# A change to a kernel

A Trainium2 kernel in raw Bass. Each change is traced through the code before it is run; then its result is given, and at the end why.

## The inputs

From the reference program:

~~~python
D_MODEL = 1024
BATCH = 1
SEQ = 256
DEPTH = 1
D_MIX = D_MODEL
RWKV_WIDTH = D_MIX // 2
RWKV_HEAD_DIM = 64
RWKV_HEADS = RWKV_WIDTH // RWKV_HEAD_DIM
DECAY_LORA = 64
ICLR_LORA = 64
GATE_LORA = 128
GLA_V_WIDTH = D_MIX - RWKV_WIDTH
GLA_HEADS = 4
GLA_DV = GLA_V_WIDTH // GLA_HEADS
GLA_DK = GLA_DV // 2
GLA_K_WIDTH = GLA_HEADS * GLA_DK
GLA_GATE_LORA = 16
GLA_TAU = 16.0
GLA_CHUNK = 16
N_GROUPS = 4
EXPERTS_PER_GROUP = 8
N_EXPERTS = N_GROUPS * EXPERTS_PER_GROUP
TOP_K = 2
D_EXPERT = 512
MOE_BLOCK = 128
RMS_EPS = 1e-6
RWKV_GN_EPS = 64e-5
RWKV_SPLITS = (RWKV_WIDTH, RWKV_WIDTH, RWKV_WIDTH, DECAY_LORA, DECAY_LORA, ICLR_LORA, ICLR_LORA, GATE_LORA)
GLA_SPLITS = (GLA_K_WIDTH, GLA_K_WIDTH, GLA_V_WIDTH, GLA_GATE_LORA, GLA_GATE_LORA, GLA_V_WIDTH)
RWKV_COLS = sum(RWKV_SPLITS)
D_IN_PROJ = RWKV_COLS + sum(GLA_SPLITS)
DEPTH_2 = 2
GRID_W = 64
CTX_LEN = 256
HEAD_DIM = 64
A_HEADS = 8
A_KV_HEADS = 2
A_GROUP = A_HEADS // A_KV_HEADS
B_HEADS = 4
C_GROUPS = 4
def setup_inputs(seed=0):
    out = dict(first_inputs(seed))
    for name, value in second_inputs(seed + 1).items():
        if name != "x":
            out[name + "_2"] = value
    return out
def setup_inputs(seed=0):
    import zlib
    import numpy as np
    out = dict(_drawn_inputs(seed))
    spreads = {}
    factors = {'rw_w2_f': 2.878,
     'rw_w2_b': 5.372,
     'rw_a0_b': 3.223,
     'rw_k_k': 2.775,
     'rw_ln_b': 8.0,
     'moe_b_coarse': 5.755,
     'moe_b_fine': 4.007,
     'norm_g_2': 2.901,
     'qk_g_2': 8.0,
     'diff_lam_2': 5.869,
     'diff_subln_g_2': 6.459}
    for name, (base, spread) in spreads.items():
        noise = np.random.default_rng([zlib.crc32(name.encode()), seed]).standard_normal(out[name].shape)
        drawn = base * np.exp(spread * noise) if base else spread * noise
        out[name] = jnp.asarray(drawn.astype(out[name].dtype))
    for name, factor in factors.items():
        out[name] = (out[name] * factor).astype(out[name].dtype)
    return out
~~~

## The kernel

This version passes the check below. Parts that the changes do not touch are left out, as marked.

~~~python
from contextlib import ExitStack
import math
import numpy as np
import concourse.bass as bass
from concourse import mybir
F32 = mybir.dt.float32
F32R = mybir.dt.float32r
BF16 = mybir.dt.bfloat16
U16 = mybir.dt.uint16
I32 = mybir.dt.int32
ACT = mybir.ActivationFunctionType
ALU = mybir.AluOpType
# ... lines 13 to 15 left out
KT = D // P
TX = 256
T2 = 2 * TX
# ... lines 19 to 22 left out
EPG = 8
NE = NG * EPG
DE = 512
DFF = 2816
NMOD = 9
RMS_EPS = 1e-6
GN_EPS = 64e-5
KAPPA = math.exp(-0.5)
TAU = 16.0
SLAB = 2048
NSLOT = 9
RCOL = 64
NXTRA = 1
FB = 256
FT = FB // P
S_WIN = 0
N_WIN = 14
# ... lines 40 to 47 stand in the diff
NOVF = (2 * TX - 1) // (CAP + 1)
NB = NE + NOVF
PERIOD = 8
OV_AT = (1, 4, 7)
MAIN_AT = (0, 2, 3, 5, 6)
NPER = NOVF // len(OV_AT)
GB = 8
NGR = -(-NB // GB)
E_SLABS = 6
N_EXP = NE * E_SLABS
B_FFN = DFF // FB
N_MOE = NB * E_SLABS
S_LAYER = S_MOE + N_MOE
SKEW = N_MOE % (NSLOT + NXTRA)
CTX_FIRST = 5
L_FFN0 = 0
L_WIN = 3 * B_FFN
# ... lines 65 to 72 left out
    return 2 + 5 * (n - 4) if n >= 4 else 0
def merge_half(h):
    return L_MERGE + 4 * h + (h > 1)
V_BRANCH = [merge_half(h) + 3 for h in range(6)]
VIRTUAL = sorted(V_BRANCH + [V_SRC, V_OUT, V_OUT + 1])
DRAM_LAYER = S_MOE + N_EXP
D_MERGE = L_MERGE
D_WOUT = D_MERGE + 18
D_FFN1 = D_WOUT + 4
D_LAYER = D_FFN1 + 3 * B_FFN
N_DRAM = DRAM_LAYER + 2 * D_LAYER
N_ATT = 33
SMALL = [("ln1", 8), ("mu", 15), ("w0", 8), ("a0", 8), ("kk", 4), ("ka", 4), ("rk", 4), ("lnw", 4),
         ("lnb", 4), ("gb", 4), ("gn", 4), ("ln2", 8), ("lnf", 8), ("rb", 36), ("ng", 48), ("qkg", 8),
         ("sub", 2), ("lam", 8), ("bada", 144), ("c", 16), ("eps", 3),
         ("erow", 31), ("eblk", 62)]
MIXP = [("router", 288), ("w2", 512), ("a2", 512), ("g2", 512), ("gw2", 256)]
ATTC = [("cs", 1024), ("c128", 128), ("s128", 128), ("cos", 256), ("sin", 256)]
KEEPC = [("ident", 128), ("o1024", 128), ("o128", 128), ("bo64", 128), ("rot", 128)]
MASKC = [("mask4", 1024), ("level", 1792), ("reset", 1024)]
# ... lines 93 to 99 stand in the diff
        out[name] = (at, n)
        at += n
    return out, at
def build(nc, slabs, xT, ctxT, small, mixp, attc, keepc, maskc, out):
    SM, NSM = places(SMALL)
    MP, NMP = places(MIXP)
    CA, NCA = places(ATTC)
    CK, NCK = places(KEEPC)
    CM, NCM = places(MASKC)
    ctx = ExitStack()
    with ctx:
        def sb(name, n):
            return ctx.enter_context(nc.sbuf_tensor(name, [P, n], F32))
        ring_at = -(-nc.sbuf_base // 32) * 32
        ring = sb("ring", NSLOT * SLAB)
        keep = sb("keep", NCK)
        par = sb("par", NSM)
# ... lines 117 to 124 left out
        rs = sb("rs", T2)
        RSR = rs[:, 0:RCOL]
        YVR, GSR = rs[0:32, 0:RCOL], rs[0:16, RCOL:2 * RCOL]
        tiny = sb("tiny", 100)
        wk_at = -(-nc.sbuf_base // 32) * 32
        wk = sb("wk", 18464)
# ... lines 131 to 156 left out
        bank = [ctx.enter_context(nc.psum_tensor(f"bank{i}", [P, 512], F32)) for i in range(8)]
# ... lines 158 to 166 left out
        AC = v3(ac_, 0, KT, T2)
        MOD = v4(mods, 0, 2, 72, 2)
        IDENT = keep[:, CK["ident"][0]:CK["ident"][0] + P]
        O1024 = keep[:, CK["o1024"][0]:CK["o1024"][0] + P]
# ... lines 171 to 173 left out
        def pc(name, i=0, n=1):
            o = SM[name][0] + i
            return par[:, o:o + n]
# ... lines 177 to 194 left out
        W_KDS = W_Y + 1024
        KDS = v3(wk, W_KDS, 4, TX)
        W_TAIL = W_KDS + 1024
        W1 = wk[:, W_TAIL:W_TAIL + 512]
        SA = wk[:, W_TAIL + 512:W_TAIL + 1024]
        ST = v3(wk, W_TAIL + 1024, 4, HD)
        BTK = wk[:, W_TAIL + 1280:W_TAIL + 1792]
        KHK = wk[:, W_TAIL + 1792:W_TAIL + 2304]
# ... lines 203 to 228 left out
        VG = v3(wk, W_TAIL, 2, 512)
        KGT = v4(wk, W_TAIL + 1024, 2, 2, P)
        STG = v4(wk, W_TAIL + 1536, 2, 2, P)
# ... lines 232 to 241 left out
        COMB = v3(rs, 0, 2, NE)
# ... lines 243 to 257 left out
        PB = v3(rs, 64, 2, GB * NGR)
        RH = v4(rs, 160, 2, GB * NGR, 2)
        OVE = rs[:, 352:352 + NOVF].bitcast(I32)
        OVN = rs[:, 368:369].bitcast(I32)
# ... lines 262 to 301 left out
        ACR = v3(over("acr", ac_at, 0, KT * T2), 0, KT, T2)
        PR = [[ac_[:, 1024 * q + 512 * m:1024 * q + 512 * m + 512] for m in range(2)] for q in range(2)]
        PTR = [[v3(ac_, 2048 + 1024 * q + 512 * m, 4, P) for m in range(2)] for q in range(2)]
        GS = [QK[:, 4, :], wk[:, 15360:15872]]
        GTMP = [wk[:, 8704:9216], wk[:, 17920:18432]]
        ca = {n: cst[:, o:o + k] for n, (o, k) in CA.items()}
        CS = ca["cs"].rearrange("p (a b) -> p a b", a=2)
        AMOD = v3(tiny, 16, 8, 2)
        GMOD = v3(tiny, 32, 8, 2)
        NM = tiny[:, 48:52]
        RSUM = tiny[:, 52:56]
        RREC = tiny[:, 56:60]
        LAMV = tiny[:, 60:64]
        LAME = tiny[:, 64:66]
        NLAM = tiny[:, 66:67]
        SUBS = tiny[:, 68:69]
        SEL32 = tiny[:, 16:48]
# ... lines 319 to 325 stand in the diff
            return sems[name]
        for name in (
            "consts xin ctxin attin sq ss sd hs hn xr slab_used proj projc shifted lin lora sig vtr vtrc cpre exps "
            "prep kk kks kk2 kkq kkd ktr ktrc mat matc w1 w1c sa sac yb ybc stp stc "
            "gu_ gu2 gln gpre gexp gprep gtr gtrc gmat gmatc gst gstc go goc ym ymc ysq yv yvd ybon ybc2 yg gsq gss "
            "gssd gsil mixr wo silc adm adr adt modc lam lamd lame lg rout2 gg uu sl fm fh av dd ad whi wlo hh hl "
            "qp qs qss qsd qn qr qd vt vtc f1 f1c f2 f2c sc nmx ex pn tr trc pv pvc ysq2 yss ysd ybd gp pj gsg gt wo2 "
            "xj dve_step act_step outd selb ones io tk tkh tkl ovf mo csz sel32").split():
            sems[name] = ctx.enter_context(nc.semaphore("s_" + name))
        for g in range(2):
            for name in ("ao", "x1", "x1c", "tb", "tu"):
                sems[f"{name}{g}"] = ctx.enter_context(nc.semaphore(f"s_{name}{g}"))
        reused = {"csq": ("w1", 4), "css": ("ktr", 2), "csd": ("ktrc", 2), "chs": ("w1c", 4), "chn": ("sa", 4),
                  "chh": ("sac", 4), "chl": ("yb", 4), "cgg": ("ybc", 4), "cuu": ("lora", 4), "csl": ("sig", 2),
                  "cfm": ("cpre", 2), "cfh": ("exps", 2), "cav": ("prep", 2), "cdd": ("stp", 2), "cad": ("stc", 2), "rx": ("kk", 1), "rxe": ("kks", 1), "posd": ("kkq", 1),
                  "s4": ("ao0", 24), "st": ("ao1", 24), "gi": ("x10", 28), "xe": ("x11", 28), "tki": ("tb0", 24),
                  "tke": ("tb1", 24), "gd": ("tu0", 28), "ge": ("tu1", 28), "pr": ("x1c0", 24), "yd": ("x1c1", 24),
# ... lines 343 to 352 left out
        def slot(n):
            if n < S_MOE:
                return n % NSLOT, n // NSLOT
            if n < S_LAYER:
                s, turn = (n - S_MOE) % (NSLOT + NXTRA), (n - S_MOE) // (NSLOT + NXTRA)
                return s, turn + (S_MOE // NSLOT if s < NSLOT else 0)
            s = (n - S_LAYER + SKEW) % NSLOT
            before = [m for m in range(S_LAYER, n) if (m - n) % NSLOT == 0 and (m - S_LAYER) % N_LAYER not in VIRTUAL]
            return s, S_MOE // NSLOT + N_MOE // (NSLOT + NXTRA) + (s < SKEW) + len(before)
        def slab(n):
            s = slot(n)[0]
            return ring[:, s * SLAB:(s + 1) * SLAB] if s < NSLOT else xtra
# ... lines 365 to 371 left out
        def slab_wait(eng, n, i=None, turns=0):
            s, turn = slot(n)
            value = 16 * (turn + 1)
            eng.wait_ge(ld[s], value if i is None else i * (16 * turns) + value)
# ... lines 376 to 479 left out
        def _(sp):
            sp.dma_start(xt_[:, :].rearrange("p (k t) -> p k t", k=KT)[:, :, 0:TX], xT).then_inc(sem("xin"), 16)
            for n in range(NSLOT):
                if n == 2:
                    sp.wait_ge(sem("consts"), 64)
                sp.dma_start(slab(n), slabs[n]).then_inc(ld[n], 16)
            with sp.Fori(0, S_MOE // NSLOT - 1) as i:
                for j in range(NSLOT):
                    sp.wait_ge(sem("slab_used"), i * NSLOT + (j + 1))
                    sp.dma_start(slab(j), slabs[bass.ds(i * NSLOT + (NSLOT + j), 1)].rearrange("a p n -> (a p) n")
                                 ).then_inc(ld[j], 16)
            def slot_free(n):
                k = n - S_MOE
# ... lines 493 to 498 left out
            def expert_load(b, n, j):
                slot_free(n)
                e, over_ = block_of(b)
                if not over_:
                    sp.dma_start(slab(n), slabs[S_MOE + E_SLABS * e + j]).then_inc(ld[slot(n)[0]], 16)
                else:
                    src = slabs[bass.ds(over_e[e] * E_SLABS + (S_MOE + j), 1)].rearrange("a p n -> (a p) n")
                    sp.dma_start(slab(n), src, cond=over_n > e).then_inc(ld[slot(n)[0]], 16)
# ... lines 507 to 515 left out
            for b in range(NB + 1):
# ... lines 517 to 519 left out
                if b < NB:
# ... lines 521 to 523 left out
                    for j in range(4):
                        if j == 2 and b in UNIT_AT:
                            unit_load(UNIT_AT[b])
                        expert_load(b, S_MOE + gu_slab(b, j), j)
                if b:
                    for j in range(2):
                        expert_load(b - 1, S_MOE + dn_slab(b - 1, j), 4 + j)
            at = DRAM_LAYER
            for n in range(S_LAYER, NSLABS):
# ... lines 533 to 535 left out
                sp.dma_start(slab(n), slabs[at]).then_inc(ld[slot(n)[0]], 16)
# ... lines 537 to 542 left out
        def _(pool):
# ... lines 544 to 548 left out
            for n in range(N_SPL):
                slab_wait(pool, S_WIN + n)
                pool.wait_ge(sem("whi"), n + 1)
                pool.tensor_tensor(wlo_of(S_WIN + n), slab(S_WIN + n), ww[n % 3][:, :].bitcast(F32), ALU.subtract
# ... lines 553 to 602 left out
            for l in range(2):
                for i in range(13):
# ... lines 605 to 607 left out
                    slab_wait(pool, n)
                    pool.wait_ge(sem("aw"), count("aw", N_ATT * l + i + 1))
                    pool.tensor_tensor(wlo_of(n), slab(n), att_whi(l, i).bitcast(F32), ALU.subtract
# ... lines 611 to 615 left out
        def _(pe):
            owed = [0]
            def used(n):
                owed[0] += n
            def group(o, pairs, signal=None, ready=None):
                last = None
                for k, (a, b) in enumerate(pairs):
                    if ready is not None:
                        name, base = ready
                        if k * KT % len(pairs) == 0:
                            pe.wait_ge(sem(name), base + k * KT // len(pairs) + 1)
                    last = pe.matmul(o, a, b, start=k == 0, stop=k == len(pairs) - 1)
                    if k == 0 and owed[0] and len(pairs) > 1:
                        last.then_inc(sem("slab_used"), owed[0])
                        owed[0] = 0
                if signal is not None:
                    last.then_inc(sem(signal), 1)
            def norm(n, T):
                for j in range(KT):
                    pe.wait_ge(sem("sq"), KT * n + j + 1)
                    mm = pe.matmul(bank[7][:, 0:T], O1024, AC[:, j, 0:T], start=j == 0, stop=j == KT - 1)
                mm.then_inc(sem("ss"), 1)
            def root_rows(n, T):
                rows = T // RCOL
                tiles = (3, 4, 0, 5, 6, 7) if n == 4 else (0, 6, 7)
                for j in tiles:
                    if j:
                        pe.wait_ge(sem("sq"), KT * n + j + 1)
                    else:
                        pe.wait_ge(sem("sacc"), count("sacc", added(n)))
                    for c in range(rows):
                        mm = pe.matmul(bank[3][0:rows, 0:RCOL], pc("erow", 15 - c, rows), HT[:, j, c * RCOL:(c + 1) * RCOL],
                                       start=j == tiles[0] and c == 0, stop=j == 7 and c == rows - 1)
                        if owed[0]:
                            mm.then_inc(sem("slab_used"), owed[0])
                            owed[0] = 0
                mm.then_inc(sem("ss"), 1)
                pe.wait_ge(sem("rrow"), count("rrow", n - 3))
                for c in range(rows):
                    mm = pe.matmul(bank[4][:, c * RCOL:(c + 1) * RCOL], IDENT[0:rows, c:c + 1].to_broadcast([rows, P]),
                                   RSR[0:rows, :], start=c == 0, stop=c == rows - 1)
                mm.then_inc(sem("rsb"), 1)
            def w8(n, half):
                s = slab(n).rearrange("p (k c) -> p k c", k=KT)
                return [s[:, k, half * P:(half + 1) * P] for k in range(KT)]
            ada_n = [0]
            def ada_t(g):
                pe.wait_ge(sem("adr"), g + 1)
                for h in range(2):
                    t = pe.matmul(bank[6 + g % 2][:, 256 + 32 * h:288 + 32 * h],
                                  SROW[:, h * P:(h + 1) * P], SEL32, start=True, stop=True)
                t.then_inc(sem("adt"), 1)
            def ada(k):
                for _ in range(k):
                    n = ada_n[0]
                    g, i = divmod(n, ADA_G)
# ... lines 672 to 682 stand in the diff
                                       start=i == 0 and k < 4, stop=last and k >= 4)
                        if k == 0 and owed[0]:
                            mm.then_inc(sem("slab_used"), owed[0])
                            owed[0] = 0
                    if last:
                        mm.then_inc(sem("adm"), 1)
# ... lines 689 to 696 stand in the diff
            def lora(d, b0):
                lo = 64 * d
                for kind, (wname, tile) in enumerate((("w2", 12), ("a2", 13))):
                    for j in range(4):
                        mm = pe.matmul(b3(b0 + 2 * kind + j // 2, 2)[:, j % 2, :],
                                       mp(wname)[lo:lo + 64, j * P:(j + 1) * P],
                                       p_tile(tile)[lo:lo + 64, :], start=True, stop=True)
                    mm.then_inc(sem("lora"), 1)
            for n in range(N_WIN):
                if n < N_SPL:
                    pe.wait_ge(sem("wlo"), n + 1)
                else:
                    slab_wait(pe, S_WIN + n)
                wait_at(pe, sem("projc"), n - 3)
                hi = ww[n % 3][:, :].rearrange("p (k c) -> p k c", k=KT)
                lo = wlo_of(S_WIN + n).rearrange("p (k c) -> p k c", k=KT)
                for half in range(2):
# ... lines 714 to 747 left out
            for d in range(2):
                if d:
                    pe.wait_ge(sem("ybc"), 2)
                    lora(1, 0)
                    ada(ADA_PREP)
# ... lines 753 to 760 left out
                for step in range(2):
# ... lines 762 to 774 left out
                    ada(ADA_MAT)
# ... lines 776 to 778 left out
                    for lv in range(7):
# ... lines 780 to 809 left out
                        if lv:
                            ada(1)
# ... lines 812 to 864 left out
            ada(ADA_GLA)
# ... lines 866 to 888 left out
            ada(ADA_GMAT)
# ... lines 890 to 908 left out
            mm.then_inc(sem("ym"), 1)
            pe.wait_ge(sem("ysq"), 1)
            for r in range(16):
                mm = pe.matmul(bank[2][0:32, 0:RCOL], pc("eblk", 30 - 2 * r, 32),
                               SQM[:, r // 4, r % 4 * RCOL:(r % 4 + 1) * RCOL], start=r == 0, stop=r == 15)
            mm.then_inc(sem("yv"), 1)
            pe.wait_ge(sem("ybon"), 1)
            for j in range(4):
                mm = pe.matmul(b3(j // 2, 2)[:, j % 2, :], BO64, TB[:, j, :], start=True, stop=True)
            mm.then_inc(sem("ybc2"), 1)
            for j in range(4):
                mm = pe.matmul(b3(4 + j // 2, 2)[:, j % 2, :], mp("g2")[:, j * P:(j + 1) * P], p_tile(14),
                               start=True, stop=True)
            mm.then_inc(sem("yg"), 1)
            pe.wait_ge(sem("yvr"), count("yvr", 1))
            for r in range(32):
                part, c = slice(r % 2 * 64, r % 2 * 64 + 64), r // 2 % 8 * RCOL
# ... lines 926 to 931 stand in the diff
                               SQM[:, r // 4, r % 4 * RCOL:(r % 4 + 1) * RCOL], start=r == 0, stop=r == 15)
            mm.then_inc(sem("gss"), 1)
            pe.wait_ge(sem("yvc"), count("yvc", 1))
            pe.wait_ge(sem("gsr"), count("gsr", 1))
            for r in range(16):
# ... lines 937 to 943 stand in the diff
                for half in range(2):
# ... lines 945 to 956 stand in the diff
                        mm = pe.transpose(bank[4 + 2 * tt + half][:, k * P:(k + 1) * P],
                                          H1[:, 4 * half + k, tt * P:(tt + 1) * P], IDENT)
                    mm.then_inc(sem("tk"), 1)
            pe.wait_ge(sem("selb"), 1)
            pe.wait_ge(sem("io"), 1)
            incl = MASK4[:, 0, P:2 * P]
            pe.matmul(bank[2][:, 0:NE], incl, SELB[:, 0, :], start=True, stop=True)
            pe.matmul(bank[2][:, NE:2 * NE], ONEB, SELB[:, 0, :], start=True, stop=False)
            pe.matmul(bank[2][:, NE:2 * NE], incl, SELB[:, 1, :], start=False, stop=True)
            pe.matmul(bank[2][:, 2 * NE:3 * NE], ONEB, SELB[:, 0, :], start=True, stop=False)
            pe.matmul(bank[2][:, 2 * NE:3 * NE], ONEB, SELB[:, 1, :], start=False, stop=True).then_inc(sem("posd"), 1)
            def put(o, a, b, start, stop, signal=None):
                mm = pe.matmul(o, a, b, start=start, stop=stop)
                if signal is not None:
                    mm.then_inc(sem(signal), 1)
                elif owed[0]:
                    mm.then_inc(sem("slab_used"), owed[0])
# ... lines 974 to 1004 left out
            def ctx_sums():
                for j in range(KT):
                    pe.wait_ge(sem("csq"), count("csq", j + 1))
                    put(bank[1][:, 0:TX], O1024, CHT[:, j, :], j == 0, j == KT - 1, "css" if j == KT - 1 else None)
# ... lines 1009 to 1032 left out
            def gate_up(b):
                for j in range(4):
                    n = S_MOE + gu_slab(b, j)
                    if b == 0:
                        pe.wait_ge(sem("xe"), count("xe", j + 1))
                    slab_wait(pe, n)
                    w = slab(n).rearrange("p (k f c) -> p k f c", k=2, f=NST)
# ... lines 1040 to 1046 left out
            def down_rows(b):
                pe.wait_ge(sem("pr"), count("pr", b + 1))
                for j in range(2):
                    n = S_MOE + dn_slab(b, j)
                    slab_wait(pe, n)
                    w = slab(n).rearrange("p (k f c) -> p k f c", k=2, f=NST)
# ... lines 1053 to 1437 left out
        def _(act):
# ... lines 1439 to 1443 left out
            def split_slab(ph, rel, i=None):
                n, un = ph["s0"] + rel, ph["unroll"]
                slab_wait(act, n, i, 3 * un // NSLOT)
                if i is not None or rel >= 3 or ph["norm"] == 7:
                    wait_at(act, sem("slab_used"), n - 2, i, 3 * un)
                act.activation(whi_of(rel), slab(n), ACT.Copy).then_inc(sem("whi"), 1)
            def split_att(l, i):
                n = att_slab(l, i)
                slab_wait(act, n)
                act.activation(att_whi(l, i), slab(n), ACT.Copy).then_inc(sem("aw"), 1)
# ... lines 1454 to 1456 left out
            def branch_high(l, br, k, tq):
                hi, _, full = branch_src(l, br)
                act.activation(hi[:, k, 0:tq], full[:, k, 0:tq], ACT.Copy).then_inc(sem("bh"), 1)
            def merged(l, j, tq):
                act.activation(merged_high(l, j)[:, 0:tq], AC[:, j, 0:tq], ACT.Copy).then_inc(sem("oh"), 1)
            def norm(n, T, ph=None, high=None):
                if ph is not None:
                    split_slab(ph, 0)
                    split_slab(ph, 1)
                sq = AC if n <= 3 else HT
                if n == 0:
                    act.wait_ge(sem("xin"), 16)
                elif n <= 3:
                    act.wait_ge(sem("xr"), n)
                for j in range(KT):
                    if n >= 4:
                        act.wait_ge(sem("xj"), 8 * (n - 4) + j + 1)
                    act.activation(sq[:, j, 0:T], XT[:, j, 0:T], ACT.Square).then_inc(sem("sq"), 1)
                act.wait_ge(sem("ss"), n + 1)
                if n <= 3:
                    act.activation(rs[:, 0:T], bank[7][:, 0:T], ACT.Sqrt, bias=pc("eps", 0)).then_inc(sem("sd"), 1)
                else:
                    act.activation(RSR[0:T // RCOL, :], bank[3][0:T // RCOL, 0:RCOL], ACT.Sqrt, bias=pc("eps", 0)[0:T // RCOL, :]
                                   ).then_inc(sem("sd"), 1)
                if n >= 3:
                    l, k = (n - 3) // 3, (n - 3) % 3
                    if ph is not None:
                        for j in range(KT):
                            act.wait_ge(sem("hs"), 8 * (n - 3) + j + 1)
                            for half in range(T // TX):
                                c = slice(half * TX, (half + 1) * TX)
                                ins = act.activation(high[j][:, c], HT[:, j, c], ACT.Identity,
                                                     bias=MOD[:, l, 24 * k + j, half:half + 1])
                            ins.then_inc(sem("hh"), 1)
                        return
                    for j in range(KT + 1):
                        if j < KT:
                            act.wait_ge(sem("hs"), 8 * (n - 3) + j + 1)
                            for half in range(T // TX):
                                o = HT[:, j, half * TX:(half + 1) * TX]
                                ins = act.activation(o, o, ACT.Identity, bias=MOD[:, l, 24 * k + j, half:half + 1],
# ... lines 1498 to 1502 left out
            ada_n = [0]
            def ada(k):
                for n in range(ada_n[0], ada_n[0] + k):
                    g = n // ADA_G
                    if n % ADA_G == ADA_G - 1 or n == N_ADA - 1:
                        act.wait_ge(sem("adm"), g + 1)
                        if g:
                            act.wait_ge(sem("adt"), g)
                        act.activation(SROW, bank[6 + g % 2][:, 0:FB], ACT.Copy).then_inc(sem("adr"), 1)
                ada_n[0] += k
            def split_in(n):
                slab_wait(act, S_WIN + n)
                if n >= 3:
                    act.wait_ge(sem("slab_used"), S_WIN + n - 2)
                act.activation(ww[n % 3][:, :], slab(S_WIN + n), ACT.Copy).then_inc(sem("whi"), 1)
# ... lines 1518 to 1526 left out
            act.activation(CSIL[:, :, 30:32], pc("c", 0, 16).rearrange("p (a b) -> p a b", b=2), ACT.Silu
                           ).then_inc(sem("silc"), 1)
            def decays(d, b0):
                for kind, (dst, bias) in enumerate(((SG_, "w0"), (BT, "a0"))):
                    act.wait_ge(sem("lora"), 2 * d + kind + 1)
                    for j in range(4):
                        ins = act.activation(dst[:, j, :], b3(b0 + 2 * kind + j // 2, 2)[:, j % 2, :], ACT.Sigmoid,
                                             bias=pc(bias, 4 * d + j))
# ... lines 1535 to 1542 left out
            for n in range(N_WIN):
                if n == 8:
# ... lines 1545 to 1548 left out
                    act.activation(SQM, SQM, ACT.Sqrt).then_inc(sem("kkq"), 1)
# ... lines 1550 to 1562 left out
            for d in range(2):
                if d:
                    decays(1, 0)
                    ada(ADA_PREP // 3)
                    powers(1)
                    ada(ADA_PREP - ADA_PREP // 3)
# ... lines 1569 to 1571 left out
                for step in range(2):
                    u = 2 * d + step
                    ada(ADA_MAT)
                    for lv in range(1, 7):
# ... lines 1576 to 1580 left out
                        ada(1)
# ... lines 1582 to 1591 left out
            act.activation(AB_, AB_, ACT.Ln, bias=pc("eps", 2)).then_inc(sem("gln"), 1)
# ... lines 1593 to 1596 left out
            ada(2)
# ... lines 1598 to 1602 left out
            act.activation(CRG, CRG, ACT.Exp, scale=1 / TAU).then_inc(sem("gexp"), 1)
            ada(ADA_GLA - 2)
            act.wait_ge(sem("gtr"), 2)
            act.activation(KGT.rearrange("p a b c -> p (a b c)"), bank[4][:, :], ACT.Copy).then_inc(sem("gtrc"), 1)
            ada(ADA_GMAT)
            for par in range(2):
                act.wait_ge(sem("go"), par + 1)
                for tt in range(2):
                    ins = act.activation(OT[:, par:4:2, tt * P:(tt + 1) * P], b3(par, 4)[:, 2 * tt:2 * tt + 2, :],
                                         ACT.Copy)
                ins.then_inc(sem("goc"), 1)
            act.activation(SIL, GOG, ACT.Silu).then_inc(sem("gsil"), 1)
            act.wait_ge(sem("ymc"), 1)
            act.activation(SQM, CEN, ACT.Square).then_inc(sem("ysq"), 1)
            act.wait_ge(sem("yv"), 1)
            act.activation(YVR, bank[2][0:32, 0:RCOL], ACT.Sqrt, bias=pc("eps", 1)[0:32, :]).then_inc(sem("yvd"), 1)
            act.activation(SQM, OT, ACT.Square).then_inc(sem("gsq"), 1)
# ... lines 1620 to 1627 stand in the diff
            def gathered(g, q):
                act.wait_ge(sem("gi"), count("gi", 4 * g + q + 1))
                if g >= 2:
                    act.wait_ge(sem("gd"), count("gd", GB * (g - 1)))
                act.activation(XG[g % 2][:, 2 * q:2 * q + 2, :, :], bank[3 if g else 3 + q][:, :].rearrange("p (k b s) -> p k b s", k=2, b=GB), ACT.Copy
                               ).then_inc(sem("xe"), 1)
            def owned(g, b):
                act.wait_ge(sem("tki"), count("tki", g + 1))
                act.activation(TW[:, GB * g:GB * g + GB, :], bank[b][:, 0:2 * GB].rearrange("p (b s) -> p b s", s=2), ACT.Copy
                               ).then_inc(sem("tke"), 1)
            for n, i in enumerate((0, 2, 1, 3)):
                act.wait_ge(sem("tk"), n + 1)
                act.activation(HTK[0][:, i // 2, (i % 2) * 512:(i % 2) * 512 + 512], bank[4 + i][:, :], ACT.Copy
                               ).then_inc(sem("tkh"), 1)
            for q in range(4):
                gathered(0, q)
            CXT = XT[:, :, TX:T2]
# ... lines 1645 to 1648 left out
            def ctx_root():
                act.wait_ge(sem("css"), count("css", 1))
                act.activation(RSC, bank[1][:, 0:TX], ACT.Sqrt, bias=pc("eps", 0)).then_inc(sem("csd"), 1)
            def ctx_shift():
                for j in range(KT + 1):
                    if j < KT:
                        act.wait_ge(sem("chs"), count("chs", j + 1))
                        act.activation(CHT[:, j, :], CHT[:, j, :], ACT.Identity, bias=MOD[:, 0, j, 1:2],
# ... lines 1657 to 1743 left out
            for l in range(2):
# ... lines 1745 to 1757 left out
                for i in range(14):
# ... lines 1759 to 1772 left out
                    if i >= 1:
# ... lines 1774 to 1776 left out
                        act.activation(RQ[(i - 1) % 2][:, 0:T], bank[2 + (i - 1) % 2][:, 0:T], ACT.Sqrt,
                                       bias=pc("eps", 0)).then_inc(sem("qsd"), 1)
# ... lines 1779 to 1801 left out
                def exps(n):
# ... lines 1803 to 1806 left out
                    for m in range(2):
                        c = 2 * (n % 2) + m
                        act.activation(PR[n % 2][m][:, k0:T2], bank[c][:, k0:T2], ACT.Exp, bias=NM[:, c:c + 1],
# ... lines 1810 to 1836 left out
                for h in range(4):
                    act.wait_ge(sem("yss"), 4 * l + h + 1)
                    act.activation(YS[h][:, 0:tq], bank[4 + h][:, 0:tq], ACT.Sqrt, bias=pc("eps", 0)).then_inc(sem("ysd"), 1)
# ... lines 1840 to 1871 left out
        def _(dve):
# ... lines 1873 to 1878 left out
            def split_slab(ph, rel, i=None):
                n, un = ph["s0"] + rel, ph["unroll"]
                wait_at(dve, sem("whi"), ph["w0"] + rel + 1, i, 3 * un)
                slab_wait(dve, n, i, 3 * un // NSLOT)
                tt_(wlo_of(n), slab(n), whi_of(rel).bitcast(F32), ALU.subtract).then_inc(sem("wlo"), 1)
            def scales(n):
                l, k = divmod(n - 3, 3)
                then(ts_(AMOD, MOD[:, l, 24 * k + 8:24 * k + 16, :], 1.0, None, ALU.add))
                w = pc("ng", 24 * l + 8 * k, 8).rearrange("p (a b) -> p a b", b=1)
                then(tt_(AMOD, AMOD, w.to_broadcast([P, 8, 2]), ALU.mult))
            def norm(n, T, ph=None, h0=None, high=None):
# ... lines 1890 to 1894 left out
                dve.wait_ge(sem("sd"), n + 1)
                if n <= 3:
                    root = rs[:, 0:T]
# ... lines 1898 to 1927 left out
                for j in range(KT):
                    w = pc(("ln1", "ln2", "lnf")[n], j)
                    o = (HT[:, j, 0:TX], H1[:, j, :], XT[:, j, 0:TX])[n]
                    ins = stt(o, XT[:, j, 0:TX], w, rs[:, 0:TX], ALU.mult, ALU.mult)
# ... lines 1932 to 1937 left out
            ada_n, ada_due = [0], [0]
            def ada(k):
                ada_due[0] += k
                while ada_n[0] < N_ADG and (ada_due[0] == N_ADA or ada_due[0] >= ADA_G * (ada_n[0] + 1) + ADA_TURN):
                    g = ada_n[0]
                    m = min(ADA_G, N_ADA - ADA_G * g)
                    dve.wait_ge(sem("adt"), g + 1)
                    bias = pc("bada", 2 * ADA_G * g, 2 * m).rearrange("p (s a b) -> p s a b", a=2, b=1)
                    tt_(mods[:, 4 * ADA_G * g:4 * ADA_G * g + 4 * m].rearrange("p (s a b) -> p s a b", a=2, b=2),
                        bank[6 + g % 2][:, 256:320].rearrange("p (a s b) -> p s a b", a=2, b=2)[:, 0:m],
                        bias.to_broadcast([P, m, 2, 2]), ALU.add).then_inc(sem("modc"), 1)
                    ada_n[0] += 1
# ... lines 1950 to 1957 left out
            for n in range(8):
# ... lines 1959 to 1965 left out
                mu = pc("mu", 2 * n, w).rearrange("p (a b) -> p a b", b=1)
                then(tt_(sh, sh, mu.to_broadcast([P, w, TX]), ALU.mult))
                tt_(p, p, sh, ALU.add).then_inc(sem("shifted"), 1)
                if n == 3:
                    dve.wait_ge(sem("shifted"), 4)
                    for j in range(4):
                        ins = ts_(KK[:, j, :], p_tile(4 + j), pc("kk", j), None, ALU.mult)
                    then(ins)
                    ts_(OMKA, pc("ka", 0, 4), -1.0, 1.0, ALU.mult, ALU.add)
# ... lines 1975 to 1989 left out
            for d in range(2):
# ... lines 1991 to 1998 left out
                if d:
                    ada(ADA_PREP // 3)
                for j in range(4):
                    ins = ts_(KH[:, j, :], BT[:, j, :], pc("ka", j), OMKA[:, j:j + 1], ALU.mult, ALU.add)
# ... lines 2003 to 2012 left out
                if d:
                    ada(ADA_PREP - ADA_PREP // 3)
                for step in range(2):
# ... lines 2016 to 2020 left out
                    ada(ADA_MAT)
# ... lines 2022 to 2026 left out
                    for lv in range(7):
# ... lines 2028 to 2043 left out
                        if lv:
                            ada(1)
# ... lines 2046 to 2054 left out
            for d in range(2):
                for j in range(2):
                    ins = ts_(U_[:, 2 * d + j, :], b3(d, 2)[:, j, :], pc("gb", 2 * d + j), None, ALU.add)
# ... lines 2058 to 2067 left out
            ada(2)
# ... lines 2069 to 2074 left out
            ada(ADA_GLA - 2)
# ... lines 2076 to 2085 left out
            ada(ADA_GMAT)
# ... lines 2087 to 2091 left out
            for j in range(4):
                ins = ts_(TB[:, j, :], TB[:, j, :], pc("rk", j), None, ALU.mult)
# ... lines 2094 to 2101 left out
            for j in range(4):
                ins = ts_(CEN[:, j, :], CEN[:, j, :], pc("lnw", j), pc("lnb", j), ALU.mult, ALU.add)
            then(ins)
            dve.wait_ge(sem("ybc2"), 1)
            for h in range(2):
                ins = stt(TB[:, 2 * h:2 * h + 2, :], b3(h, 2), 64.0, PT_[:, 8 + 2 * h:10 + 2 * h, :], ALU.mult, ALU.mult)
            then(ins)
            then(tt_(CEN, CEN, TB, ALU.add))
            dve.wait_ge(sem("gssd"), 1)
            dve.reciprocal(GSR, GSR).then_inc(sem("gsr"), 1)
            dve.wait_ge(sem("yg"), 1)
            for h in range(2):
                tt_(MIX[:, 2 * h:2 * h + 2, :], CEN[:, 2 * h:2 * h + 2, :], b3(4 + h, 2), ALU.mult)
            dve.wait_ge(sem("gsil"), 1)
            dve.wait_ge(sem("gsb"), count("gsb", 1))
            for h in range(2):
                ins = tt_(OT[:, 2 * h:2 * h + 2, :], OT[:, 2 * h:2 * h + 2, :], b3(2 + h, 2), ALU.mult)
            then(ins)
# ... lines 2120 to 2132 stand in the diff
            then(ins)
            def b1(r, n):
                return r.rearrange("p (a b) -> p a b", b=1).to_broadcast([P, 2, n])
            def first(out_, values, best, eq, count):
                n = out_.shape[2]
                then(tt_(eq, values, b1(best, n), ALU.is_equal))
                for tt in range(2):
                    ins = dve.tensor_tensor_scan(count[:, tt, :], RESET[:, 1:1 + n], eq[:, tt, :], 0.0, ALU.mult, ALU.add)
                then(ins)
                then(stt(out_, count, 1.0, eq, ALU.is_equal, ALU.mult))
            coarse, fine = LG[:, :, 0:NG], LG[:, :, NG:NG + NE]
            then(dve.tensor_reduce(R1[0], coarse, AX_X, ALU.max))
            tt_(RC[0], coarse, b1(R1[0], NG), ALU.subtract)
            first(RC[3], coarse, R1[0], RC[1], RC[2])
            then(ts_(RC[3], RC[3], 1.0, 1e30, ALU.subtract, ALU.mult))
            then(tt_(RT[0].rearrange("p t (g e) -> p t g e", g=NG), fine.rearrange("p t (g e) -> p t g e", g=NG),
                     RC[3].rearrange("p t (g e) -> p t g e", e=1).to_broadcast([P, 2, NG, EPG]), ALU.add))
# ... lines 2150 to 2240 left out
            def ctx_scale():
                then(ts_(AMODC, MOD[:, 0, 8:16, 1], 1.0, None, ALU.add))
                tt_(AMODC, AMODC, pc("ng", 0, 8), ALU.mult)
# ... lines 2244 to 2294 left out
            def ffn(ph, after=None):
# ... lines 2296 to 2313 left out
                def down(b, i):
                    for m in range(nd):
# ... lines 2316 to 2327 left out
                        else:
                            o = AC[:, m * per:(m + 1) * per, 0:T]
                            (tt_(o, o, s, ALU.add) if b else dve.tensor_copy(o, s)).then_inc(sem("ad"), 1)
                def step(b, i):
                    last = b == ph["nb"] - 1
                    if last:
                        dve.wait_ge(sem("ad"), a0 + nd * (b - 1))
                        for j in range(KT):
                            ins = gated(j, AC[:, j, :])
# ... lines 2337 to 2358 left out
            for l in range(2):
# ... lines 2360 to 2364 left out
                lm = pc("lam", 4 * l, 4).rearrange("p (a b) -> p a b", b=2)
# ... lines 2366 to 2370 left out
                ts_(SUBS, pc("sub", l), 1.0 - lam_init, None, ALU.mult)
# ... lines 2372 to 2374 left out
                for i in range(14):
                    if i < 13:
# ... lines 2377 to 2380 left out
                        stt(QK[:, t, 0:T], bank[QB[i % 3]][:, 0:T], pc("qkg", 4 * l + row), r, ALU.mult, ALU.mult
# ... lines 2382 to 2429 left out
                def merged_low(j):
                    dve.wait_ge(sem("oh"), count("oh", 8 * l + j + 1))
                    tt_(ACR[:, j, 0:tq], AC[:, j, 0:tq], merged_high(l, j)[:, 0:tq].bitcast(F32), ALU.subtract
                        ).then_inc(sem("ol"), 1)
                def att_low(i):
                    n = att_slab(l, i)
                    slab_wait(dve, n)
                    dve.wait_ge(sem("aw"), count("aw", N_ATT * l + i + 1))
                    tt_(wlo_of(n), slab(n), att_whi(l, i).bitcast(F32), ALU.subtract).then_inc(sem("al"), 1)
# ... lines 2439 to 2457 left out
                for n in range(24):
# ... lines 2459 to 2464 left out
                    if n < 8:
                        tt_(AC[:, j, 0:tq], a, b, ALU.mult).then_inc(sem("gt"), 1)
                    else:
                        then(tt_(GTMP[n % 2][:, 0:tq], a, b, ALU.mult))
                        tt_(AC[:, j, 0:tq], AC[:, j, 0:tq], GTMP[n % 2][:, 0:tq], ALU.add).then_inc(sem("gt"), 1)
# ... lines 2470 to 2495 left out
def _cols(w, c0, n):
    out = np.zeros((P, KT, FB), np.float32)
    out[:, :, 0:n] = w[:, c0:c0 + n].reshape(KT, P, n).transpose(1, 0, 2)
    return out.reshape(P, SLAB)
def _rows(w, r0):
    return w[r0:r0 + FB].reshape(FT, P, D).transpose(1, 0, 2).reshape(P, SLAB)
# ... lines 2502 to 2536 left out
    inv = np.power(np.float32(10000.0), -np.arange(nf, dtype=np.float32) / np.float32(nf)).astype(np.float32)
    row = np.repeat(np.arange(rows, dtype=np.float32), grid_w)
    col = np.tile(np.arange(grid_w, dtype=np.float32), rows)
    ang = np.concatenate([row[:, None] * inv, col[:, None] * inv], -1)
    cos, sin = (np.tile(f(ang).T, (4, 1)) for f in (np.cos, np.sin))
    return np.concatenate([cs, np.cos(b) * norm, -np.sin(b) * norm, cos, sin], 1).astype(np.float32)
def _slabs(g):
    out = np.empty((N_DRAM, P, SLAB), np.float32)
    w = g["w_in"][0]
    rw = 3 * RW + 2 * 64 + 2 * 64 + 128
    q, k, v = rw, rw + 256, rw + 512
    gl, og = rw + 1024, rw + 1056
    gates = np.zeros((D, P), np.float32)
    gates[:, 0:16] = w[:, gl:gl + 16]
    gates[:, 32:48] = w[:, gl + 16:gl + 32]
    w = np.concatenate([w[:, 0:rw], w[:, q:q + 256], w[:, k:k + 256], gates, w[:, v:v + 512], w[:, og:og + 512]], 1)
    for n in range(N_WIN):
# ... lines 2554 to 2560 stand in the diff
        first = at + max(3 * b - 1, 0)
        out[first], out[first + 1] = gate, up
        out[at + 3 * b + (4 if b < nb - 1 else 2)] = down
    for e in range(NE):
        m = S_MOE + E_SLABS * e
        gu = np.stack([g["moe_w_gate"][0, e], g["moe_w_up"][0, e]], axis=1)
        for j in range(4):
            out[m + j] = gu[2 * j * P:(2 * j + 2) * P].reshape(2, P, 2 * DE).transpose(1, 0, 2).reshape(P, SLAB)
        for j in range(2):
            out[m + 4 + j] = _rows(g["moe_w_down"][0, e], j * FB)
    for l in range(2):
        s = DRAM_LAYER + D_LAYER * l
        for f, at in enumerate((L_FFN0, D_FFN1)):
            wi, wo = g["ffn_wi_2"][l, f], g["ffn_wo_2"][l, f]
            for b in range(B_FFN):
                block_slabs(s + at, B_FFN, b, _cols(wi, b * FB, FB), _cols(wi, DFF + b * FB, FB), _rows(wo, b * FB))
# ... lines 2577 to 2579 left out
        for c0, cols in ((None, 2), (512, 1), (768, 2), (1280, 2)):
            for c in range(cols):
                src = w[:, heads] if c0 is None else w
                out[s + L_WIN + o] = _cols(src, (c0 or 0) + c * FB, FB)
# ... lines 2584 to 2589 left out
        for at, br in enumerate((0, 2, 1)):
            b = wb[br][heads] if br == 0 else wb[br]
            for h in range(2):
                m = s + D_MERGE + 6 * at + 3 * h
                for c in range(2):
                    out[m + c] = _cols(w, 2816 + D * br + (2 * h + c) * FB, FB)
                out[m + 2] = b[:, h * 512:(h + 1) * 512].reshape(4, P, 512).transpose(1, 0, 2).reshape(P, SLAB)
        for n in range(4):
            out[s + D_WOUT + n] = _cols(g["w_out_2"][l], n * FB, FB)
    return out
def _small(g):
# ... lines 2601 to 2622 left out
    put("eps", np.array([[RMS_EPS, GN_EPS, 1.0]]))
# ... lines 2624 to 2660 left out
~~~

## The check

Each version is built for the chip and then run in the instruction-level simulator with its race detector on. The run must end, and the outputs must be finite and agree with the reference within bounds. A version can fail by a data race, a semaphore race, a deadlock, NaN or inf, wrong values, a read of memory that it has not written, or a refusal by the build. The simulator fills memory that was never written with NaN and refuses most reads of bytes that still belong to an earlier tile. The race detector takes semaphore waits and drains, with what follows from them, as order. Queue order serves between TensorE's matmuls and transposes, except in the row-tile case below; on another engine it does not order a compute instruction's write after an earlier compute instruction's read, whatever the distance. It also counts as data races, when nothing orders them, two engines on one PSUM bank and 32-partition quadrant, reads included; two matmuls from different row tiles of one tiling mode into one bank and quadrant; and two Pool instructions in which different Q7 cores both read or both write the same 16 partitions, the cores being counted from each operand's start partition. A wait on an engine's compute instruction covers its earlier compute instructions. Most reads of SBUF or PSUM bytes last written under another tensor's name are refused, padding included.

## Change 1, to the kernel above

~~~diff
--- before.py
+++ after.py
@@ -40,8 +40,11 @@
 N_SPL = 8
 S_ADA = S_WIN + N_WIN
 N_ADA = 2 * NMOD * D // FB
-S_WOUT = S_ADA + N_ADA
-S_MOE = S_WOUT + 4
+N_LATE = 8
+S_WOUT = S_ADA + N_ADA - N_LATE
+S_MOE = S_ADA + N_ADA + 4
+def ada_slab(n):
+    return S_ADA + n + (4 if n >= N_ADA - N_LATE else 0)
 CAP = 32
 NCAP = TX // CAP - 1
 NLEAD = 7
@@ -93,7 +96,7 @@
 ADA_G = 16
 N_ADG = -(-N_ADA // ADA_G)
 ADA_TURN = 3
-ADA_PREP, ADA_MAT, ADA_GLA, ADA_GMAT = 12, 1, 16, 8
+ADA_PREP, ADA_MAT, ADA_GLA, ADA_GMAT, ADA_NORM = 12, 1, 10, 4, 4
 def places(layout):
     at, out = 0, {}
     for name, n in layout:
@@ -319,7 +322,7 @@
         whl = over("whl", wk_at, W_BT, KT * TX)
         WHL = v3(whl, 0, KT, TX)
         ww = [over(f"ww{i}", wk_at, o, SLAB) for i, o in enumerate((W_KR, W_VT, W_KDS))]
-        SROW = wk[:, W_TAIL + 2304:W_TAIL + 2560]
+        SROW = rs[:, TX:T2]
         CSIL = v3(wk, W_TAIL + 2560, 8, 62)
         sems = {}
         def sem(name):
@@ -672,11 +675,11 @@
                     if n == 0:
                         pe.wait_ge(sem("silc"), 1)
                         pe.wait_ge(sem("sel32"), 1)
-                    slab_wait(pe, S_ADA + n)
+                    slab_wait(pe, ada_slab(n))
                     if i == 0 and g >= 2:
                         pe.wait_ge(sem("modc"), g - 1)
                     last = i == ADA_G - 1 or n == N_ADA - 1
-                    s = slab(S_ADA + n).rearrange("p (k c) -> p k c", k=KT)
+                    s = slab(ada_slab(n)).rearrange("p (k c) -> p k c", k=KT)
                     for k in range(KT):
                         strip = slice(32 * (k % 4), 32 * (k % 4) + 32)
                         mm = pe.matmul(bank[6 + g % 2][strip, 0:FB], CSIL[:, k, 30 - 2 * i:62 - 2 * i], s[:, k, :],
@@ -689,8 +692,6 @@
                     used(1)
                     if g and i == ADA_TURN - 1:
                         ada_t(g - 1)
-                    if n == N_ADA - 1:
-                        ada_t(g)
                     ada_n[0] += 1
             pe.wait_ge(sem("consts"), 64)
             norm(0, TX)
@@ -926,6 +927,7 @@
                 mm = pe.matmul(bank[2 + r // 16][part, c:c + RCOL], IDENT[0:32, r:r + 1].to_broadcast([32, 64]),
                                YVR, start=True, stop=True)
             mm.then_inc(sem("yvb"), 1)
+            ada(ADA_NORM)
             pe.wait_ge(sem("gsq"), 1)
             for r in range(16):
                 mm = pe.matmul(bank[6][0:16, 384:384 + RCOL], pc("erow", 15 - r, 16),
@@ -937,7 +939,7 @@
                 mm = pe.matmul(bank[2 + r // 8][:, r % 8 * RCOL:(r % 8 + 1) * RCOL],
                                IDENT[0:16, r:r + 1].to_broadcast([16, P]), GSR, start=r % 8 == 0, stop=r % 8 == 7)
             mm.then_inc(sem("gsb"), 1)
-            ada(N_ADA - ada_n[0])
+            ada(N_ADA - N_LATE - ada_n[0])
             pe.wait_ge(sem("mixr"), 1)
             for n in range(4):
                 slab_wait(pe, S_WOUT + n)
@@ -945,12 +947,17 @@
                     group(b3(n, 2)[:, half, :], [(w, MIX[:, k, :]) for k, w in enumerate(w8(S_WOUT + n, half))],
                           "wo" if half else None)
                 used(1)
+            pe.wait_ge(sem("adr"), N_ADG - 1)
             norm(1, TX)
+            ada(N_LATE)
             pe.wait_ge(sem("hn"), 16)
             router = mp("router").rearrange("p (k n) -> p k n", k=KT)
             for tt in range(2):
                 group(bank[tt][:, 0:36], [(H1[:, k, tt * P:(tt + 1) * P], router[:, k, :]) for k in range(KT)],
                       "lg" if tt else None)
+                if tt == 0:
+                    ada_t(N_ADG - 1)
+            pe.wait_ge(sem("modc"), N_ADG)
             for half in range(2):
                 for tt in range(2):
                     for k in range(4):
@@ -1620,8 +1627,10 @@
             act.wait_ge(sem("gss"), 1)
             act.activation(GSR, bank[6][0:16, 384:384 + RCOL], ACT.Sqrt, bias=pc("eps", 0)[0:16, :], scale=D / P
                            ).then_inc(sem("gssd"), 1)
-            ada(N_ADA - ada_n[0])
+            ada(ADA_NORM)
+            ada(N_ADA - N_LATE - ada_n[0])
             norm(1, TX)
+            ada(N_LATE)
             act.wait_ge(sem("rx"), count("rx", 1))
             act.activation(RC[0], RC[0], ACT.Exp)
             act.activation(RT[1], RT[1], ACT.Exp).then_inc(sem("rxe"), 1)
@@ -2120,13 +2129,15 @@
             for h in range(4):
                 ins = stt(MIX[:, 4 + h, :], OT[:, h, :], pc("gn", h), SIL[:, h, :], ALU.mult, ALU.mult)
             ins.then_inc(sem("mixr"), 1)
-            ada(N_ADA - ada_due[0])
+            ada(ADA_NORM)
+            ada(N_ADA - N_LATE - ada_due[0])
             for n in range(4):
                 dve.wait_ge(sem("wo"), n + 1)
                 x = XT[:, 2 * n:2 * n + 2, 0:TX]
                 ins = tt_(x, x, b3(n, 2), ALU.add)
             ins.then_inc(sem("xr"), 1)
             norm(1, TX)
+            ada(N_LATE)
             dve.wait_ge(sem("lg"), 1)
             for tt in range(2):
                 ins = tt_(LG[:, tt, :], bank[tt][:, 0:36], pc("rb", 0, 36), ALU.add)
@@ -2554,7 +2565,7 @@
         out[S_WIN + n] = _cols(w, n * FB, FB)
     for n in range(N_ADA):
         l, c = divmod(n, N_ADA // 2)
-        out[S_ADA + n] = _cols(g["w_ada_2"][l], c * FB, FB)
+        out[ada_slab(n)] = _cols(g["w_ada_2"][l], c * FB, FB)
     for n in range(4):
         out[S_WOUT + n] = _cols(g["w_out"][0], n * FB, FB)
     def block_slabs(at, nb, b, gate, up, down):
~~~

### Trace

1. Hunks in order.
- H1: `N_LATE = 8`; with N_ADA = 2·9·1024/256 = 72 and S_ADA = 14, S_WOUT moves from 86 to 78; S_MOE stays 90; `ada_slab(n)` = 14+n for n<64, 18+n otherwise.
- H2: ADA_GLA 16→10, ADA_GMAT 8→4, new ADA_NORM = 4.
- H3: SROW moves from `wk` to `rs[:, 256:512]`.
- H4: PE `ada` uses `ada_slab(n)`.
- H5: the last `ada_t(g)` leaves `ada`.
- H6: PE `ada(4)` after `yvb`.
- H7: PE `ada` up to 64 before `mixr`.
- H8: PE waits `adr>=4`, `norm(1)`, `ada(8)`, `ada_t(4)` between the router groups, waits `modc>=5` before the transposes into banks 4 to 7.
- H9: ACT `ada(4)`, `ada` to 64, `norm(1)`, `ada(8)`.
- H10: DVE the same three calls.
- H11: host slab placement.

2. Counters. The calls before GLA: PREP 12 (d=1 only) plus 2 d × 2 steps × (ADA_MAT 1 + 6) = 28, total 40. Old: 56 after GLA, 64 after GMAT, 72 at the end, matching N_ADA. New: 50, 54, 58, 64, 72. N_ADG = 5; group g uses bank 6+g%2: g0 (n 0–15) bank 6, g1 bank 7, g2 (32–47) bank 6, g3 (48–63) bank 7, g4 (64–71) bank 6. `ada_t(g-1)` fires at i=2: n = 18, 34, 50, 66.

3. Slab order. Does PE consume slabs in the order SP loads them? PE: ada 0..63 = slabs 14..77, wout 78..81, ada 64..71 = slabs 82..89. Host writes the same indices through `ada_slab` and S_WOUT. The Fori loop loads slab m after `slab_used >= m-8`; its last trip (i=8, j=8) loads slab 89 after 81. Owed counts are flushed on the next first matmul: slab 77's on wout group 0, slab 81's on ada n=64 at k=0, slab 89's on router group tt=0. Slab 82 needs count 74, given during ada 60. Slab 89 needs 81 (slab 80 consumed), flushed in wout group 3. Order is sequential; no wait starves.

4. GLA section, deadlock? ACT runs `ada(2)` (n 40,41: no action), then after `gexp` `ada(8)` (42..49), which at n=47 waits `adm>=3`, `adt>=2`. PE gives adt 2 at n=34 and adm 3 at n=47 inside `ada(ADA_GLA)` (40..49). The old code had the same wait at the same ACT position. PE's `ada_t(2)` now falls at n=50, in `ada(ADA_GMAT)`, and needs `adr>=3`, given before ACT's `gtr` wait. PE n=48 needs `modc>=2`: DVE handles g=1 at due ≥ 35. DVE handles g=2 at due ≥ 51, now in its `ada(ADA_GMAT)` (54), waiting `adt>=3`, which PE gives in its own `ada(ADA_GMAT)`. PE lines 866 to 888 are left out; nothing printed makes a cycle.

5. Bank 6 around `gss`. PE writes `bank[6][0:16, 384:448]` after `gsq`; ACT reads it after `gss`. DVE reads `bank[6][:, 256:320]` for g=2 in `ada(ADA_GMAT)`. The Trainium skill, "PSUM — Partial Sum Buffer", counts disjoint columns of one bank and quadrant as a collision. Is DVE's g=2 read ordered before PE's gss write? PE waits `yvr` before the `yvb` matmuls; `yvr` follows ACT's `yvd`, at a DVE place after line 2087 (its increment is in left-out lines), and PE also waits `ybon`, whose TB is made at DVE line 2092 after `ada(ADA_GMAT)`. A wait on a later DVE instruction covers the read. PE's `ada(4)` in H6 (n 54..57) writes bank 7 only, which no other engine reads until `adm>=4`. Closed.

6. End of group 3. PE does n 58..63 after `gsb`, raising `adm` to 4. ACT after `gssd`: n=63 waits `adm>=4`, `adt>=3`, copies bank 7 to SROW, `adr` = 4. PE's `gsb` needs `gsr` ← `gssd`, which precedes ACT's wait. DVE at due 58 and 64 needs 67 for g=3: no action. No cycle. PE `norm(1)` overwrites `bank[7][:, 0:256]`; `pe.wait_ge(sem("adr"), N_ADG - 1)` orders it after ACT's read of the g3 sums.

7. SROW in `rs[:, 256:512]`. Norms 0 and 1 use `rs[:, 0:256]`; YVR, GSR lie in 0:128; no overlap. ACT writes before PE reads through `adr`; the next write waits `adt>=g`. The routing views overlap: RH spans 160 to 160+2·48·2 for NB around 47, OVE 352, OVN 368. Their writers are in left-out lines, on DVE after `dve.wait_ge(sem("lg"), 1)`, and for RH also on Pool after DVE's `selb`; `lg` is on router group tt=1, issued after `ada_t(4)`, and DVE's `ada(8)` waits `adt>=5`. The last SROW read is covered.

8. Group 4 start on bank 6. PE n=64 waits `modc>=3` (DVE's g2 read). ACT's read of `bank[6][0:16, 384:448]` is covered by `gsr` ← `gssd`. The `start` on k<4 clears bank 6's bits per quadrant; nothing is accumulating there. Closed.

9. `ada_t(3)` now falls after `norm(1)`. PE sequence: norm matmuls into `bank[7][:, 0:256]`, last one `then_inc(sem("ss"), 1)`; then `ada(8)`: n=64, 65, 66; at n=66 (g=4, i=2) `ada_t(3)` does `pe.wait_ge(sem("adr"), 4)` and writes `bank[7][:, 256:288]` and `[288:320]` on all 128 partitions. ACT `norm(1)`: `act.wait_ge(sem("ss"), 2)`, then `act.activation(rs[:, 0:T], bank[7][:, 0:T], ACT.Sqrt, ...).then_inc(sem("sd"), 1)`. Is ACT's bank 7 read ordered with PE's bank 7 write? PE's waits between `ss` and `ada_t(3)`: slab loads 82..84, `modc>=3`, `adr>=4`.
- `adr` 4 comes from ACT's copy before its norm, so it does not cover the Sqrt.
- `modc` 3 comes from DVE long before.
- Loads 82..84 follow `slab_used` 74..76, raised by PE during ada 60..62.
- `pe.wait_ge(sem("hn"), 16)`, which would follow `sd`, stands after `ada(N_LATE)`.
In the other direction, ACT waits on nothing from PE after `ss` before the Sqrt; `adt` is waited only at n=71. In the old code n=66 ran before wout and `norm(1)`, so `ss` covered it. Two engines touch bank 7, all four quadrants, unordered: a bank conflict that exists on every schedule.

10. Remaining places. DVE `ada(8)` after its norm: g=3 waits `adt>=4` and reads bank 7 after `sd` 2, so it is ordered after ACT's Sqrt. g=4 waits `adt>=5`; PE gives it after `hn>=16` (DVE norm, earlier) and `adr>=5` (ACT n=71 after `adm` 5, `adt` 4). No cycle. ACT's copy of bank 6 for g4 precedes `ada_t(4)` via `adr>=5`. Transposes into banks 6 and 7 wait `modc>=5`. For n=1 ACT's `norm` has no `hn` part, as it is under `n >= 3`. The MOD readers `ctx_scale` and `ctx_shift` come after waits that follow PE's later work, so after `modc` 5. Operands: SROW in SBUF fp32 as matmul stationary and ACT output, legal; SBUF size is unchanged.

11. Weighing. Slab order, counts and waits show no deadlock; SROW's move is covered. One fault is certain: PE's `ada_t(3)` write into `bank[7][:, 256:320]` against ACT's Sqrt read of `bank[7][:, 0:256]` in `norm(1)`, with no wait in either direction. The forecast is a data race by PSUM bank conflict on bank 7.

Verdict before the run: it fails with a data race (chance of passing: 6 in 100).

### Result

The version failed with a data race.

~~~text
PsumBankConflict: PSUM bank conflict (core 0): PE WRITE(bank7) and the earlier Activation READ(bank7) both use PSUM bank 7, partitions 0-31, and nothing orders them: the earlier instruction is Activation instruction #166 and engine PE is only synchronized with Activation instructions through #165.
Prior Instruction I-22625 : ACT Activation wait:S[s_ss]>=2 out=[dt.float32@rs_set:[[512, 128], [1, 256]]] in=[dt.float32@bank7_set:[[512, 128], [1, 256]], dt.float32@par_set+345:[[441, 128], [1, 1]], 1, 0] func=ActivationFunctionType.Sqrt  update:S[s_sd]++1
Current Instruction I-6016 :  PE Matmult wait:S[s_adr]>=4 out=[dt.float32@bank7_set+256:[[512, 128], [1, 32]]] in=[dt.float32@tiny_set+16:[[100, 128], [1, 32]], dt.float32@rs_set+256:[[512, 128], [1, 128]]] start_tensor_calc=True stop_tensor_calc=True tile_size=(128, 128) tile_position=(0, 0) 
~~~

## Trying a fix

Step 9 found it: at the wait `s_adr>=4` PE is only synchronized with Activation instructions through #165, while #166 is the `Sqrt` that reads `bank7`. A repair can order `ada_t(3)` after that read; its own increment `sd`, second count, does so directly.

~~~diff
--- before.py
+++ after.py
@@ -950,4 +950,5 @@
             pe.wait_ge(sem("adr"), N_ADG - 1)
             norm(1, TX)
+            pe.wait_ge(sem("sd"), 2)
             ada(N_LATE)
             pe.wait_ge(sem("hn"), 16)
~~~

Norm 0 raises `sd` to 1 and norm 1 to 2, so PE passes only after the `Sqrt` has read bank 7. That `Sqrt` needs only `ss` 2, raised before the new wait, so no cycle arises. Later increments of `sd` follow on the same engine. The remaining risk is a second fault in left-out lines, likely a user of `rs[:, 256:512]` or a reader of the modulation sums that the old order covered. Chance of passing: 84 in 100.

The patched version passed the check.

The pass confirms the cause, in the simulator only, as the patched version was not run on a chip. The wait cures the fault but adds more order than needed: it also holds the matmuls of n = 64, 65 and 66 until the `Sqrt` is done, giving up their overlap with it. A wait just before `ada_t(3)` would keep that overlap. The forecast's second fault, a guess at left-out lines, did not show.

## Why change 1 failed

The Trainium skill, "PSUM — Partial Sum Buffer", states the rule that decides the case: two engines that access one bank and quadrant at the same time collide even at disjoint columns. Before the change, `ada_t(3)` ran ahead of `norm(1)`, so the `ss` count covered it. A chip would be harmed when the accesses overlap (not run): the run ends with status 1004 and colliding reads mostly return wrong data.

The trace in hindsight. Step 9 decided it and holds. Steps 4, 5, 7 and 10 rested partly on left-out lines: TensorE's GLA code, the `yvr` and `ybon` increments, the writers of RH, OVE and OVN, and the places where the readers of MOD are called. The patched version keeps the change's order of calls and `SROW = rs[:, TX:T2]`, and adds only the wait on `sd`; its pass settles these doubts for the simulator only. The trace named no second fault.

To carry over. When matmul work moves past a norm or another phase, list every PSUM bank it writes, including writes triggered from inside a counter-driven helper such as `ada_t(g - 1)`. Check that the waits order each write against other engines' reads and writes in the same bank and quadrant, even where the columns are disjoint.
